# A change to a kernel

A Trainium2 kernel in raw Bass. Each change is traced through the code before it is run; then its result is given, and at the end why.

## The inputs

From the reference program:

~~~python
D_MODEL = 1024
BATCH = 1
SEQ = 512
DEPTH = 2
GRID_W = 64
CTX_LEN = 256
N_MIXERS = 2
GLA_HEADS = 4
GLA_DK = D_MODEL // 2
GLA_DV = D_MODEL
GLA_DK_HEAD = GLA_DK // GLA_HEADS
GLA_DV_HEAD = GLA_DV // GLA_HEADS
GLA_LOW_RANK = 16
GLA_GATE_NORM = 16.0
GLA_CHUNK = 64
ROPE_BASE = 10000.0
NA_HEADS = 16
NA_HEAD_DIM = D_MODEL // NA_HEADS
NA_KH = 8
NA_KW = 16
D_FF = 2816
CONV_W = 3
EPS = 1e-6
BLOCK = 128
MLA_HEADS = 8
MLA_NOPE = 64
MLA_ROPE = 32
MLA_V = 64
MLA_Q_RANK = 384
MLA_KV_RANK = 256
SB_HEADS = 8
SB_DIM = 64
RET_HEADS = 8
RET_DK = 64
RET_DV = 64
BRANCH_WIDTH = 512
N_BRANCH = 3
D_FF_2 = 4 * D_MODEL
IN_SIZES = (MLA_Q_RANK, MLA_KV_RANK, MLA_ROPE,
            SB_HEADS * SB_DIM, SB_HEADS * SB_DIM, SB_HEADS * SB_DIM,
            RET_HEADS * RET_DK, RET_HEADS * RET_DK, RET_HEADS * RET_DV, RET_HEADS * RET_DV,
            N_BRANCH * D_MODEL)
D_IN = sum(IN_SIZES)
_drawn_inputs = setup_inputs
def setup_inputs(seed=0):
    out = dict(first_inputs(seed))
    for name, value in second_inputs(seed + 1).items():
        if name != "x":
            out[name + "_2"] = value
    return out
def setup_inputs(seed=0):
    import zlib
    import numpy as np
    out = dict(_drawn_inputs(seed))
    spreads = {}
    factors = {'norm1_g': 4.853,
     'norm2_g': 4.669,
     'ffn_conv_b': 7.171,
     'gla_a_b': 4.37,
     'gla_norm_g': 8.0,
     'na_rpb': 8.0,
     'norm_mix_g_2': 2.799,
     'mla_q_norm_g_2': 8.0,
     'mla_kv_norm_g_2': 8.0,
     'ret_norm_g_2': 6.805,
     'final_norm_g_2': 8.12,
     'norm_mlp_g_2': 5.118}
    for name, (base, spread) in spreads.items():
        noise = np.random.default_rng([zlib.crc32(name.encode()), seed]).standard_normal(out[name].shape)
        drawn = base * np.exp(spread * noise) if base else spread * noise
        out[name] = __import__('jax').numpy.asarray(drawn.astype(out[name].dtype))
    for name, factor in factors.items():
        out[name] = (out[name] * factor).astype(out[name].dtype)
    return out
~~~

## The kernel

This version passes the check below. Parts that the changes do not touch are left out, as marked.

~~~python
import itertools
import numpy as np
import concourse.bass as bass
from concourse import mybir
ALU = mybir.AluOpType
ACT = mybir.ActivationFunctionType
AX = mybir.AxisListType
F32 = mybir.dt.float32
F32R = mybir.dt.float32r
U8 = mybir.dt.uint8
I32 = mybir.dt.int32
D = 1024
T0, TC, TL = 768, 256, 512
FF = 2816
KB = 1024
# ... lines 16 to 22 left out
ONE = [(0, TL)]
TOK6 = [128 * i for i in range(6)]
TOK4 = [128 * i for i in range(4)]
class Line:
    def __init__(self, e, sem, at, real):
        self.e, self.sem, self.at, self.real, self.n, self.met, self.came = e, sem, at, real, 0, {}, {}
    def did(self, *name):
        self.n += 1
        self.at[name] = (self.sem, self.n)
        return self.sem
    def note(self, *name):
        self.at[name] = (self.sem, self.n)
    def lands(self, sem, *name):
        self.came[sem.name] = self.came.get(sem.name, 0) + 16
        self.at[name] = (sem, self.came[sem.name])
        return sem
    def wait_ge(self, *names):
        if not self.real:
            return
        most = {}
        for name in names:
            sem, value = self.at[name]
            if value > most.get(sem.name, (None, self.met.get(sem.name, 0)))[1]:
                most[sem.name] = (sem, value)
        for sem, value in most.values():
            self.e.wait_ge(sem, value)
            self.met[sem.name] = value
# ... lines 50 to 61 left out
def weight_plan():
    plan, side_at = [], []
    def S(name, idx, k0, kt, cols, banks):
        plan.append((name, idx, k0, kt, tuple(cols), sum(w for _, _, w in cols), tuple(banks)))
# ... lines 66 to 70 left out
    V = (0, 1, 2, 3, 4, 5)
# ... lines 72 to 77 left out
        for _ in range(n):
# ... lines 79 to 81 left out
        side = ada(fill)
        for half in range(2):
# ... lines 84 to 101 left out
    side = ada(FILL_IN)
    for ct in range(8):
# ... lines 104 to 113 left out
    for ct in range(8):
# ... lines 115 to 119 left out
    for ct in range(8):
# ... lines 121 to 123 left out
    for ct in range(8):
        S("na_w_qkv", (0,), 0, 8, plain(128 * ct), next(turn))
    turn = turns(8, 2)
    for ct in range(8, 16):
# ... lines 128 to 131 left out
    for ct in range(8):
# ... lines 133 to 136 left out
        for ct in range(5):
# ... lines 138 to 162 left out
        for ct in range(8):
# ... lines 164 to 169 left out
        for ct in range(8):
            S("w_out_2", (l,), 0, 8, plain(128 * ct), next(turn))
        turn = turns(8, 1)
        for half in range(2):
# ... lines 174 to 185 left out
        at = 0
# ... lines 187 to 226 left out
    for k, half, v in itertools.product(range(2), repeat=3):
# ... lines 228 to 257 left out
def build(nc, A, out):
    sm = small_layout()
    plan, side_at = weight_plan()
# ... lines 261 to 272 left out
    def at(name, shape, dt, off):
        return nc.alloc_sbuf_tensor_at(name, shape, dt, offset=BASE + int(off))
    def ring(name, n, off, shape=(128, TL), dt=F32):
        size = 4 * int(np.prod(shape[1:]))
        full = tuple(slice(None) for _ in shape)
        return [at(f"{name}{i}", list(shape), dt, off + size * i)[full] for i in range(n)]
    P0 = 46 * KB
    oC, oA, oX0, oV, oR, oT = (P0 + x * KB for x in (0, 24, 72, 96, 120, 144))
    SMT = at("small", [128, 448], F32, 0)
# ... lines 282 to 286 left out
    FIX = at("fix", [128, 256], F32, 4 * KB)
    IDENT, ONES = FIX[:, 0:128], FIX[:, 128:256]
    CS = at("cs", [128, 48], F32, 5 * KB)
# ... lines 290 to 293 left out
    PS = [nc.alloc_psum_tensor(f"ps{i}", [128, 512], F32)[:, :] for i in range(8)]
    X = at("x", [128, 8, T0], F32, oC)
    XT, CTX = A["x_t"].rearrange("(k p) t -> p k t", p=128), A["ctx_t"].rearrange("(k p) t -> p k t", p=128)
    def col(name, i=0):
        a, _ = sm[name]
        return SMT[:, a + i:a + i + 1]
# ... lines 300 to 326 left out
    NORM = [(ring(f"nrs{b}_", 1, oV + 8 * KB * b), ring(f"ntr{b}_", 3, oV + 2 * KB + 8 * KB * b)) for b in range(2)]
# ... lines 328 to 395 left out
    def lat(t, k):
        return t[:, k, TC:]
    BH = at("bh", [128, 8, TL], F32R, oA)
    BL = at("bl", [128, 8, TL], F32R, oA + 16 * KB)
    B = Buf(BH, BL)
    TAB = at("tab", [128, 4, TL], F32, oA + 32 * KB)
    C2 = at("c2", [128, 1024], F32, oA + 40 * KB)
# ... lines 403 to 412 stand in the diff
    CQ = at("cq", [128, 5, TL], F32, oX0 + 36 * KB)
    CH = at("ch", [128, 5, TL], F32R, oX0 + 16 * KB)
    CL = at("cl", [128, 5, TL], F32R, oX0 + 26 * KB)
    C = Buf(CH, CL)
    VM = at("vm", [128, 4, 512], F32, W)
    KR = at("kr", [128, TL], F32, W + 8 * KB)[:, :]
# ... lines 419 to 425 left out
    def sv(kt, h=None):
        if h is None:
            return X[:, 2 * kt:2 * kt + 2, 0:256]
        return X[:, 2 * kt + h // 4, 64 * (h % 4):64 * (h % 4) + 64]
# ... lines 430 to 448 left out
    UTMP = ring("utmp", 2, oX0 + 66 * KB)
    UH = at("uh", [128, 16, TL], F32R, oX0)
    UL = at("ul", [128, 16, TL], F32R, oX0 + 32 * KB)
    U = Buf(UH, UL)
    RL = ring("rl", 3, oX0 + 80 * KB)
# ... lines 454 to 459 stand in the diff
    def sb_block(rings, h, x):
# ... lines 461 to 471 left out
    def input_scaled(e, q, k):
        for r, v in enumerate("lc"):
            x, rs = X[:, k, 0:TC] if r else X[:, k, TC:], NORM[r][0][0][:, 0:(TL, TC)[r]]
            q.wait_ge(("rs", "g" + v), ("x_ctx",) if r else ("x_lat", k // 4), ("sq", "x", k, r))
            e.tensor_tensor(x, x, rs, ALU.mult).then_inc(q.did("xr", k, r))
    def fence(name):
        return [(name, n) for n in ("pe", "act", "dve", "pool")]
    def pe_program(q):
# ... lines 480 to 482 left out
        def chunk(name):
            i = next(count)
            assert plan[i][0] == name, (plan[i], name)
            return i
        def bank(b, *by):
            q.wait_ge(*emptied.get(b, ()))
            emptied[b] = by
            return PS[b]
        def lin(name, V, ready, segs, parts=((8, 0),)):
            ps, job = None, None
            for pi, (kt, x0) in enumerate(parts):
                i = chunk(name)
                if ps is None:
                    job = i + len(parts) - 1
                    ps = [PS[b] for b in plan[i][6]]
                q.wait_ge(("hi", i))
                for k in range(kt):
                    q.wait_ge(*ready(x0 + k))
                    for ti, (w, xs) in enumerate(((WHI, V.hi), (WHI, V.lo), (WLO, V.hi))):
                        if ti == 2:
                            q.wait_ge(("lo", i))
                        for si, (p, (c0, n)) in enumerate(zip(ps, segs)):
                            if pi == 0 and k == 0 and ti == 0:
                                bank(plan[i][6][si], ("ev", job, si))
                            m = e.matmul(p[:, 0:n], tiles(w, i)[:, k, :], xs[:, x0 + k, c0:c0 + n],
                                         start=pi == 0 and k == 0 and ti == 0, stop=i == job and k == kt - 1 and ti == 2,
                                         skip_group_check=True)
                m.then_inc(q.did("mm", i))
# ... lines 511 to 525 left out
        def lin_pair(names, V, ready, segs):
            js = [chunk(name) for name in names]
            ps = [[PS[b] for b in plan[i][6]] for i in js]
            for k in range(8):
                for i, p2 in zip(js, ps):
                    if k == 0:
                        for si, b in enumerate(plan[i][6]):
                            bank(b, ("ev", i, si))
                    q.wait_ge(("hi", i), *ready(k))
                    for ti, (w, xs) in enumerate(((WHI, V.hi), (WHI, V.lo), (WLO, V.hi))):
                        if ti == 2:
                            q.wait_ge(("lo", i))
                        for p, (c0, n) in zip(p2, segs):
                            m = e.matmul(p[:, 0:n], tiles(w, i)[:, k, :], xs[:, k, c0:c0 + n],
                                         start=k == 0 and ti == 0, stop=k == 7 and ti == 2, skip_group_check=True)
                    if k == 7:
                        m.then_inc(q.did("mm", i))
        def lin_tok(name, V, ready, chunks, tts, x0=0, beside=None):
            for g in range(chunks):
                i = chunk(name)
                if g == 0:
                    last = i + chunks - 1
                q.wait_ge(("hi", i), ("lo", i))
                for ti, (b, c0) in enumerate(zip(plan[i][6], tts)):
                    p = bank(b, ("ev", last, ti)) if g == 0 else PS[b]
                    for k in range(2):
                        q.wait_ge(*ready(x0 + 2 * g + k))
                        for pi, (w, xs) in enumerate(((WHI, V.hi), (WHI, V.lo), (WLO, V.hi))):
                            m = e.matmul(p, xs[:, x0 + 2 * g + k, c0:c0 + 128], tiles(w, i)[:, k, :],
                                         start=g == 0 and k == 0 and pi == 0,
                                         stop=g == chunks - 1 and k == 1 and pi == 2, skip_group_check=True)
                m.then_inc(q.did("mm", i))
                if beside:
                    beside()
        def square_sum(S, k, n, p, start, stop, r=0, buf=1):
            q.wait_ge(("sq", S, k, r), ("fix",))
            e.matmul(p[:, 0:n], ONES, SQ[buf][:, 0:n], start=start, stop=stop, skip_group_check=True
                     ).then_inc(q.did("sqmm", S, k, r))
        def stats_add(S, k, last, ctx=None):
            if last:
                p = bank(*stats_bank[S])
                q.wait_ge(("sqacc", S, last - 1) if last > 1 else ("sq", S, 0, 0), ("fix",))
                e.matmul(p, ONES, SQ[0], start=True, stop=False, skip_group_check=True).then_inc(q.did("sqmm", S, "acc"))
                square_sum(S, k, TL, p, False, True)
            if ctx is not None:
                if k == 0:
                    bank(7, ("ln", S, 1))
                square_sum(S, k, TC, PS[7], k == 0, k == 7, r=1)
        stats_bank = {}
        def with_stats(S, step, ctx=None, last=True):
            stats_bank[S] = (6, ("ln", S, 0))
            for ct in range(8):
                step(ct)
                if ct:
                    stats_add(S, ct - 1, None, ctx)
            if last:
                stats_add(S, 7, 7, ctx)
# ... lines 583 to 613 left out
        def beside(side, n=1):
# ... lines 615 to 659 left out
        side = ada_beside(FILL_IN)
# ... lines 661 to 663 left out
        for ct in range(2, 8):
# ... lines 665 to 673 left out
        for ct in range(8):
# ... lines 675 to 801 left out
        for _ in outputs(3):
# ... lines 803 to 818 left out
        def conv_ffn(i, segs, side, fill):
# ... lines 820 to 827 left out
            for half in range(2):
# ... lines 829 to 840 left out
                def out_ct(ct):
                    lin("ffn_w_out", YF, y_of, segs, ((8, 0), (3, 8)))
                    if half:
                        next(side, None)
                    else:
# ... lines 846 to 852 stand in the diff
                    q.note("fhalf", i)
# ... lines 854 to 856 left out
        lr = lambda k: [("nl", "nl", k)]
        lin_pair(["na_w_qkv", "na_w_qkv"], H, lr, [SEGL])
        for ct in range(2, 8):
            lin("na_w_qkv", H, lr, [SEGL])
        hr = h_ready("n")
        for ct in range(8, 16):
# ... lines 863 to 902 left out
        with_stats("na", lambda ct: lin("na_w_out", NY, lambda k: [("aol", "na", k)], ONE))
        def tables():
            q.note("end_tabs", "pe")
            for _ in range(4):
# ... lines 907 to 936 stand in the diff
                lin("mla_w_uq_2", C, cr, ONE, ((3, 0),))
                yield
                rotate(4 if g == 0 else 7, ("mq", l, g), PM, QR[g], ("mraw", l, g))
            def m_queries():
                lin("mla_w_uq_2", C, cr, ONE, ((3, 0),))
# ... lines 942 to 962 left out
            def m_values(n):
                j, i = MLA_ITEMS[n]
                o = bank(6, ("aol", f"mla{l}", j)) if i == 0 else PS[6]
                for c in range(i + 1):
                    q.wait_ge(("aT", l, n, 0), ("aT", l, n, 1), ("vm", l, c))
                    for b in range(2):
                        h = 2 * j + b
                        m = e.matmul(o[64 * b:64 * b + 64, 128 * i:128 * i + 128], VM[:, c, 64 * h:64 * h + 64],
                                     m_tile(MPT, n, b)[:, 128 * c:128 * c + 128], start=c == 0, stop=c == i,
                                     skip_group_check=True)
# ... lines 973 to 1116 left out
            last = last_tiles()
# ... lines 1118 to 1131 left out
            for half in range(2):
                for jj in range(16):
                    if half == 0 and jj < 2:
                        if jj:
                            lin_pair(["w_up_2", "w_up_2"], B, ur, ONE)
# ... lines 1137 to 1142 stand in the diff
                    with_stats(f"mlp{l}", down)
                else:
                    for ct in range(8):
                        down(ct)
                    q.note("uhalf", l)
        q.note("end_mlp2", "pe")
    def act_program(q):
# ... lines 1150 to 1153 left out
        last = [-1]
        def high_half():
            j = last[0] = next(made)
            q.wait_ge(("raw", j), *([("mm", j - NS)] if j >= NS else []), *([("gom", 3, 1, 1)] if 0 < j - CORE < 3 else []))
            e.activation(flat(WHI, j), raw(j), ACT.Copy).then_inc(q.did("hi", j))
        def chunk(name, held=0, until=N):
            i = next(count)
            assert plan[i][0] == name, (plan[i], name)
            while last[0] < min(i - held + LOOK, until - 1, N - 1):
                high_half()
            return i
        def ln_exp():
            if table[0] != "lnexp":
                e.preload_act_table_set("natural_log_exp_and_others")
                table[0] = "lnexp"
        def other_table(f):
            table[0] = f
        def norm_high(N_, stats, si, srcs, hi_of, mem, free, wid=D, bias=None, rbank=6):
            (rs,), tr = mem
            n = hi_of(0).shape[-1] if len(hi_of(0).shape) == 2 else TL
            ln_exp()
            q.wait_ge(("sqmm", stats, srcs - 1, si), ("small",), *free)
            e.activation(rs[:, 0:n], PS[rbank][:, 0:n], ACT.Ln, scale=1.0 / wid, bias=col("eps")
                         ).then_inc(q.did("ln", stats, si))
            q.wait_ge(("ln", stats, si))
            e.activation(rs[:, 0:n], rs[:, 0:n], ACT.Exp, scale=-0.5).then_inc(q.did("rs", N_))
            for k in range(srcs):
                t = tr[k % 3][:, 0:n]
                if len(hi_of(k).shape) == 3:
                    t = t.rearrange("p (r c) -> p r c", r=8)
                q.wait_ge(("nt", N_, k), *free)
                if bias is None:
                    e.activation(hi_of(k), t, ACT.Copy).then_inc(q.did("nh", N_, k))
                else:
                    e.activation(hi_of(k), t, ACT.Identity, bias=bias(k)).then_inc(q.did("nh", N_, k))
                if k:
                    yield
            yield
# ... lines 1192 to 1197 left out
        def square(S, k, r, src, buf, *ready):
            q.wait_ge(*ready)
            n = src.shape[-1]
            e.activation(SQ[buf][:, 0:n], src, ACT.Square).then_inc(q.did("sq", S, k, r))
        sq_by = [[], []]
# ... lines 1203 to 1210 left out
        def with_stats(S, step, ctx=False, high=None):
            def srcs(ct):
                own = [(lat(X, ct), [("x", S, ct, 0)])]
                return own + [(X[:, ct, 0:TC], [("x", S, ct, 1)])] if ctx else own
            for ct in range(8):
                step(ct)
                if ct:
                    stats_square(S, ct - 1, 7, srcs(ct - 1))
# ... lines 1219 to 1224 stand in the diff
        q.wait_ge(("cs_zero",))
        e.activation(CS[:, 0:16].rearrange("p (k v) -> p v k", v=2), SMT[:, ca:ca + 16].rearrange("p (v k) -> p v k", v=2),
                     ACT.Silu).then_inc(q.did("cs"))
        def input_squares(r, ks):
            for k in ks:
                q.wait_ge(*([("x_ctx",)] if r else [("x_lat", k // 4)]))
                e.activation(SQX[r][k], X[:, k, 0:TC] if r else lat(X, k), ACT.Square).then_inc(q.did("sq", "x", k, r))
        def input_rms(r):
            rs = NORM[r][0][0][:, 0:(TL, TC)[r]]
# ... lines 1234 to 1257 left out
        def evac_qk(i, ct):
            for si, (c0, n) in enumerate(HALF):
                q.wait_ge(("mm", i), *f0)
                e.activation((Qt if ct < 4 else Kt)[:, ct % 4, c0:c0 + n], PS[plan[i][6][si]][:, 0:n], ACT.Copy,
                             scale=128.0 ** -0.5 if ct < 4 else 1.0).then_inc(q.did("ev", i, si))
            q.note("qk", ct)
        pair = [chunk("gla_w_in", n) for n in range(2)]
        for ct, i in enumerate(pair):
            evac_qk(i, ct)
        for ct in range(2, 8):
# ... lines 1268 to 1299 left out
        for ct in range(8):
# ... lines 1301 to 1355 left out
        for _ in new:
# ... lines 1357 to 1391 left out
        for _ in outputs(3):
# ... lines 1393 to 1400 left out
        def conv_ffn(i, segs, mixer, side, fill):
# ... lines 1402 to 1405 left out
            else:
                for _ in norm_high("f1l", mixer, 0, 8, lambda k: lat(AH, k), FNORM[0], f + [("acol", 1, 1)],
                                   bias=lambda k: mod(1, 3, 0, k)):
# ... lines 1409 to 1425 left out
            for half in range(2):
# ... lines 1427 to 1436 left out
                def out_ct(ct):
# ... lines 1438 to 1446 stand in the diff
        conv_ffn(0, SEGS, "gla", iter(()), iter(()))
# ... lines 1448 to 1451 left out
        def n_norm(r, dst):
            for _ in norm_high("n" + "lc"[r], "ffn0", r, 8, dst, NNORM[r], f + [("acol", 1, 0)],
                               bias=lambda k: mod(1, 0, r, k), rbank=6 + r):
# ... lines 1455 to 1461 left out
        pair = [chunk("na_w_qkv", n) for n in range(2)]
        third = chunk("na_w_qkv")
        for ct, i in enumerate(pair + [third]):
# ... lines 1465 to 1468 left out
        for ct in range(3, 8):
            evac_q(chunk("na_w_qkv"), ct)
        for ct in range(8):
# ... lines 1472 to 1508 left out
        def tables():
            q.note("end_tabs", "act")
            for n in range(2):
# ... lines 1512 to 1517 left out
                e.activation(RR, RR, ACT.Abs).then_inc(q.did("rabs", n))
                q.wait_ge(("rabs", n))
                e.activation(TAB[:, 2 * n, :], RR, ACT.Sin, bias=col("hpi"), scale=-1.0).then_inc(q.did("cos", n))
                yield
        conv_ffn(1, [SEGL], "na", tables(), iter(()))
        def in_place(N_, stats, f):
            ln_exp()
            q.wait_ge(("sqmm", stats, 7, 0), *f)
            e.activation(PRS, PS[6], ACT.Ln, scale=1.0 / D, bias=col("eps")).then_inc(q.did("ln", stats, 0))
# ... lines 1527 to 1553 stand in the diff
                    stats_square(f"kv{l}", ct - 4, 1, [(CQ[:, ct - 1, :], [("cq", l, ct - 1)])])
                if ct == 4:
                    for _ in norm_high(f"q{l}", f"q{l}", 0, 3, lambda k: CH[:, k, :], BNORM, f, 384, rbank=6):
                        pass
            for _ in norm_high(f"kv{l}", f"kv{l}", 0, 2, lambda k: CH[:, 3 + k, :], BNORM, [("nl", f"q{l}", 2)], 256, rbank=7):
# ... lines 1559 to 1570 stand in the diff
                e.activation(QR[g], PS[7], ACT.Copy, scale=96.0 ** -0.5).then_inc(q.did("ev", i, 0))
                q.note("mraw", l, g)
            def m_queries(j):
                i = chunk("mla_w_uq_2")
                q.wait_ge(("mm", i), *(f2 if j < 2 else [("as", l, 4 * j - 5)]))
                e.activation(QN[j % 2], PS[7], ACT.Copy, scale=96.0 ** -0.5).then_inc(q.did("ev", i, 0))
# ... lines 1577 to 1607 left out
            for ti, b in enumerate(plan[i][6]):
                q.wait_ge(("mm", i), *f2)
                e.activation(VM[:, ti, :], PS[b], ACT.Copy).then_inc(q.did("ev", i, ti))
# ... lines 1611 to 1613 left out
            for n in range(16 + 4):
                if n >= 4:
                    m_values(n - 4)
                if n < 16:
# ... lines 1618 to 1623 stand in the diff
                    sb_keys(0)
                j, i = divmod(n, 4)
# ... lines 1626 to 1726 left out
            last_ = last_tiles()
# ... lines 1728 to 1748 left out
            def out_ct(ct):
# ... lines 1750 to 1762 left out
            pair = [chunk("w_up_2", n) for n in range(2)]
# ... lines 1764 to 1767 left out
            q.wait_ge(("sqmm", f"out{l}", 7, 0), ("small",), *f)
            e.activation(URS, PS[6], ACT.Ln, scale=1.0 / D, bias=col("eps")).then_inc(q.did("ln", f"out{l}", 0))
            q.wait_ge(("ln", f"out{l}", 0))
            e.activation(URS, URS, ACT.Exp, scale=-1.0).then_inc(q.did("urs", l))
            for half in range(2):
                for jj in range(0 if half else 2, 16):
                    evac_u(third if (half, jj) == (0, 2) else chunk("w_up_2"), jj, half)
# ... lines 1775 to 1782 stand in the diff
        q.note("end_mlp2", "act")
        in_place("fin2", "mlp1", fence("end_mlp2"))
    def dve_program(q):
        e = q.e
        count = itertools.count()
        last = [-1]
        def low_half():
            j = last[0] = last[0] + 1
            q.wait_ge(("hi", j), *([("mm", j - NS)] if j >= NS else []), *([("gom", 3, 1, 1)] if 0 < j - CORE < 3 else []))
            e.tensor_tensor(flat(WLO, j), raw(j), flat(WHI, j).bitcast(F32), ALU.subtract).then_inc(q.did("lo", j))
        def chunk(name, held=0, until=N):
            i = next(count)
            assert plan[i][0] == name, (plan[i], name)
            while last[0] < min(i - held + LOOK, until - 1, N - 1):
                low_half()
            return i
        def norm_low(N_, stats, srcs, x_of, scale, hi_of, lo_of, mem, free, bias=None):
# ... lines 1800 to 1807 left out
                    e.tensor_tensor(lo_of(k), tile(k), hi_of(k).bitcast(F32), ALU.subtract).then_inc(q.did("nl", N_, k))
# ... lines 1809 to 1849 left out
        def beside(side, n=1):
# ... lines 1851 to 1860 left out
            e.tensor_tensor(lat(AL, k), NORM[0][1][k % 3], lat(AH, k).bitcast(F32), ALU.subtract).then_inc(q.did("nl", "gl", k))
# ... lines 1862 to 1905 left out
        side = ada_beside(FILL_IN)
# ... lines 1907 to 1910 left out
        for ct in range(2, 8):
# ... lines 1912 to 1917 left out
        for _ in range(8):
# ... lines 1919 to 1921 left out
        for ct in range(8):
# ... lines 1923 to 2036 left out
        def add_res(S, ct, i, part, psi, c0, n, ev, *ready, perm=False):
# ... lines 2038 to 2041 left out
            q.wait_ge(("mm", ev[1]), ("mod", i, 2 * part + 1), *ready)
            e.scalar_tensor_tensor(x, p, mod(i, part, 0 if c0 >= TC else 1, ct), x, ALU.mult, ALU.add).then_inc(q.did(*ev))
            q.note("x", S, ct, ev[2])
        def gla_out(ct):
            i = chunk("gla_w_out")
            for si, (c0, n) in enumerate(SEGS):
                add_res("gla", ct, 0, 2, PS[plan[i][6][si]], c0, n, ("ev", i, si),
# ... lines 2049 to 2054 stand in the diff
            if i == 0:
                norm_two("f0", 0, 1, FNORM, f, lambda k, r: [("x", mixer, 7, 1)])
            else:
                for _ in norm_low("f1l", None, 8, lambda k: (lat(X, k), [("x", mixer, 7, 0)]),
# ... lines 2059 to 2081 left out
                    e.tensor_tensor(c, c, PS[plan[iv][6][si]][:, 0:w], ALU.mult).then_inc(q.did("ev", iv, si))
# ... lines 2083 to 2085 left out
            for half in range(2):
# ... lines 2087 to 2100 left out
                for ct in range(8):
                    chunk("ffn_w_out")
                    c = chunk("ffn_w_out")
# ... lines 2104 to 2112 stand in the diff
                scale_cols(1, 1)
        conv_ffn(0, SEGS, "gla", iter(()), ada_beside(FILL_FFN))
# ... lines 2115 to 2133 left out
        for _ in range(5 + 16):
# ... lines 2135 to 2164 left out
        for ct in range(8):
            i = chunk("na_w_out")
            add_res("na", ct, 1, 2, PS[plan[i][6][0]], TC, TL, ("ev", i, 0), perm=True)
        def tables():
# ... lines 2169 to 2174 left out
            for n, iname in enumerate(("inv_mla", "inv_ret")):
# ... lines 2176 to 2183 left out
                for s, (c, src) in enumerate(((-C1, ANG), (-C2_, RR), (-float(C3), RR))):
                    q.wait_ge(("tb", n, 2 + s))
                    e.scalar_tensor_tensor(RR, KKt, c, src, ALU.mult, ALU.add).then_inc(q.did("tb", n, 3 + s))
                q.wait_ge(("tb", n, 5))
                e.tensor_scalar(RR, RR, 3.1415925, -3.1415925, ALU.min, ALU.max).then_inc(q.did("ang", n))
# ... lines 2189 to 2192 left out
        def in_place(N_, S, gname):
            for k in range(8):
# ... lines 2195 to 2201 stand in the diff
        def add_x(S, ct, i):
            x = lat(X, ct)
            q.wait_ge(("mm", i))
            e.tensor_tensor(x, PS[plan[i][6][0]], x, ALU.add).then_inc(q.did("ev", i, 0))
            q.note("x", S, ct, 0)
# ... lines 2207 to 2221 stand in the diff
                                      BNORM, f):
                        pass
            for _ in norm_low(f"kv{l}", None, 2, lambda k: (CQ[:, 3 + k, :], [("cq", l, 3 + k)]),
                              lambda k: col("kv_norm", 2 * l + k), lambda k: CH[:, 3 + k, :], lambda k: CL[:, 3 + k, :],
                              BNORM, [("nl", f"q{l}", 2)]):
# ... lines 2227 to 2234 stand in the diff
            def m_rope(g):
                chunk("mla_w_uq_2")
# ... lines 2237 to 2239 left out
                e.tensor_tensor(QR[g], QR[g], TMP[0], ALU.add).then_inc(q.did("mq", l, g))
            def m_keys(j):
                i = chunk("mla_w_ukv_2")
                q.wait_ge(("mm", i), *(f2 if j < 2 else [("as", l, 4 * j - 5)]))
                e.tensor_copy(KN[j % 2], PS[plan[i][6][0]]).then_inc(q.did("ev", i, 0))
# ... lines 2245 to 2272 left out
            for n in range(16 + 4):
# ... lines 2274 to 2283 left out
                    next(rope, None)
                if j < 3 and i == 1:
# ... lines 2286 to 2291 stand in the diff
                for x, kts in enumerate(SBT):
                    w = sum(TL - 128 * kt for kt in kts)
# ... lines 2294 to 2325 left out
            def ret_rotate(j, n):
                name, dst, b = (("rq", RQ), ("rk", RK))[n] + (n if j else 6 + n,)
                free = f if j < 2 else [("rs", l, j - 2, 2)]
# ... lines 2329 to 2403 left out
                    e.tensor_tensor(o, PS[plan[i][6][0]], G[m % 2], ALU.mult).then_inc(q.did("ev", i, 0))
# ... lines 2405 to 2431 left out
                e.tensor_tensor(t, PS[plan[i][6][0]], URS, ALU.mult).then_inc(q.did("ev", i, 0))
# ... lines 2433 to 2441 left out
            for half in range(2):
                for jj in range(0 if half else 2, 16):
                    if (half, jj) != (0, 2):
                        chunk("w_up_2")
                    evac_u(jj, half)
# ... lines 2447 to 2458 stand in the diff
        for k in range(4, 8):
            input_scaled(e, q, k)
        q.note("end_norm0", "pool")
        for ct in range(8):
            x = (Qt if ct < 4 else Kt)[:, ct % 4, TC:]
            q.wait_ge(("ropemm", ct), ("cg",))
            e.tensor_tensor(x, x, COS, ALU.mult).then_inc(q.did("rcos", ct))
# ... lines 2466 to 2481 left out
        e.memset(X[:, 6, 0:256], 0.0).then_inc(q.did("nzero"))
        square_sums("na", 7)
# ... lines 2484 to 2490 stand in the diff
            e.tensor_tensor(src, src, cos, ALU.mult).then_inc(q.did("rotc", *name))
# ... lines 2492 to 2566 left out
        for _ in range(2):
            side()
        load(lat4(X, 0), XT[:, 0:4, :], "x_lat", 0)
        for _ in range(2):
            side()
        load(lat4(X, 4), XT[:, 4:8, :], "x_lat", 1)
        for _ in range(2):
            side()
        load(X[:, :, 0:TC], CTX, "x_ctx")
        for _ in range(6):
            side()
        weights(1)
        for _ in range(4):
# ... lines 2580 to 2657 left out
    plan, _ = weight_plan()
    flat = np.empty(sum(128 * c[3] * c[5] for c in plan), f)
    at = 0
    for name, idx, k0, kt, cols, w, _ in plan:
        W = srcs[name][idx]
# ... lines 2663 to 2675 left out
    sm = small_layout()
    small = np.zeros((128, sm["_n"]), f)
# ... lines 2678 to 2737 left out
~~~

## The check

Each version is built for the chip and then run in the instruction-level simulator with its race detector on. The run must end, and the outputs must be finite and agree with the reference within bounds. A version can fail by a data race, a semaphore race, a deadlock, NaN or inf, wrong values, a read of memory that it has not written, or a refusal by the build. The simulator fills memory that was never written with NaN and refuses most reads of bytes that still belong to an earlier tile.

## Change 1, to the kernel above

~~~diff
--- before.py
+++ after.py
@@ -403,10 +403,15 @@
     PM, PR, CAUSAL, STRICT, SNEG, NTRI, NONES, BONES = (C2[:, 128 * i:128 * i + 128] for i in range(8))
     COSM, SINM, COSR, SINR = (TAB[:, i, :] for i in range(4))
     GR = ring("gr2_", 2, oA + 44 * KB)
-    POSI = at("posi", [128, TL], I32, oA)
-    POSF, ANG, KKt, RR = ring("rt", 4, oA + 2 * KB)
-    PRS = at("prs", [128, TL], F32, oT)[:, :]
     W = oR
+    POSI = at("posi", [128, TL], I32, W + 30 * KB)
+    POSF, ANG, KKt, RR = ring("rt", 4, W + 32 * KB)
+    PRS, BRS = ring("prs", 2, oX0 + 44 * KB)
+    MS = ring("ms", 2, W + 22 * KB)
+    FG = at("fg", [128, 8], F32, 5 * KB + 704)
+    BRC = at("brc", [128, 8], F32, 5 * KB + 736)
+    SQF = [X[:, 2 * i:2 * i + 2, 0:256] for i in range(2)]
+    BTR = ring("bt", 2, oA + 44 * KB)
     BNORM = (ring("brs", 1, W + 18 * KB), ring("btr", 3, W + 20 * KB))
     YS = [Buf(at(f"y{n}h", [128, 4, TL], F32R, oX0 + 16 * KB * i), at(f"y{n}l", [128, 4, TL], F32R, oX0 + 16 * KB * i + 8 * KB))
           for i, n in enumerate("abc")]
@@ -454,6 +459,11 @@
     NA_ITEMS = [(j, i) for j in range(8) for i in range(4)]
     KIND = (0, 1, 1, 2)
     MLA_ITEMS = [(j, i) for j in range(4) for i in range(4)]
+    TABLE_STEPS = (1, 1, 2, 2, 1, 1, 0, 0)
+    def entry_gain(l, k):
+        return col("norm_mix", 8 + k) if l else FG[:, k:k + 1]
+    def halved(ap):
+        return ap.rearrange("p (a k) -> p a k", a=2)
     def sb_sp(h):
         a, b = SP1[2 * h % 4], SP1[(2 * h + 1) % 4]
         return {0: SP0[h % 2], 1: a, 2: b[:, 0:256], 3: b[:, 256:384]}
@@ -846,7 +856,7 @@
                         beside(fill, 2)
                 if half:
                     beside(fill)
-                    with_stats(S, out_ct, True if i == 0 else None)
+                    with_stats(S, out_ct, True if i == 0 else None, last=i == 0)
                 else:
                     for ct in range(8):
                         out_ct(ct)
@@ -907,30 +917,39 @@
                 yield
         conv_ffn(1, [SEGL], tables(), iter(()))
         q.note("end_block1", "pe")
-        for k in range(8):
-            if k == 0:
-                bank(7, ("ln", "x2", 0))
-            square_sum("x2", k, TL, PS[7], k == 0, k == 7, 0, k % 2)
         def rotate(b, name, P, src, *ready):
             p = bank(b, ("rot0", *name))
             q.wait_ge(*ready, ("c2",))
             e.matmul(p, P, src, start=True, stop=True, skip_group_check=True).then_inc(q.did("rotmm", *name))
         for l in range(2):
             q.note(f"end_mlp{l}", "pe")
-            br = lambda k: [("nl", f"b{l}", k)]
+            br, bu = lambda k: [("nl", f"b{l}", k)], lambda k: [("nl", f"bu{l}", k)]
             q.note(f"end_bnorm{l}", "pe")
             stats_bank[f"q{l}"] = (6, ("ln", f"q{l}", 0))
             stats_bank[f"kv{l}"] = (7, ("ln", f"kv{l}", 0))
-            lin_pair(["w_in_2", "w_in_2"], B, br, ONE)
-            stats_add(f"q{l}", 0, None)
+            lin_pair(["w_in_2", "w_in_2"], B, bu, ONE)
+            stats_add("mlp0" if l else "ffn1", 7, 7)
+            if l == 0:
+                p = bank(7, ("ms",))
+                q.wait_ge(("sqacc", "fin", 6))
+                e.matmul(halved(p), ONES, SQF[0], start=True, stop=False, skip_group_check=True)
+                q.wait_ge(("sqf", 7))
+                e.matmul(halved(p), ONES, SQF[1], start=False, stop=True, skip_group_check=True).then_inc(q.did("sqfmm"))
             for ct in range(2, 6):
-                lin("w_in_2", B, br, ONE)
+                lin("w_in_2", B, bu, ONE)
+                if ct == 3:
+                    p = bank(7, ("rc", l))
+                    q.wait_ge(("br", l))
+                    for t in range(4):
+                        m = e.matmul(p[:, 2 * t:2 * t + 2], BRS[:, 128 * t:128 * t + 128], IDENT[:, 0:2], start=True, stop=True,
+                                     skip_group_check=True)
+                    m.then_inc(q.did("rcmm", l))
                 if ct < 4:
                     stats_add(f"q{l}", ct - 1, 2 if ct == 3 else None)
                 else:
                     stats_add(f"kv{l}", ct - 4, 1 if ct == 5 else None)
             q.note(f"end_latent{l}", "pe")
-            lin_tok("w_in_2", B, br, 4, TOK4)
+            lin_tok("w_in_2", B, bu, 4, TOK4)
             rotate(6, ("kr", l), PM, KR, ("cq", l, 5))
             cr = lambda k: [("nl", f"q{l}", k) if k < 3 else ("nl", f"kv{l}", k - 3)]
             def m_rope(g):
@@ -1137,6 +1156,8 @@
                             stats_add(f"out{l}", 7, 7)
                         continue
                     lin("w_up_2", B, ur, ONE)
+                if half:
+                    q.note("upped", l)
                 def down(ct):
                     lin("w_down_2", U, lambda k: [("ul", l, half, k)], ONE, ((8, 0), (8, 8)))
                 if half:
@@ -1219,6 +1240,12 @@
             if high:
                 high(7)
             stats_square(S, 7, 7, srcs(7))
+        def entry_high(l, S, k, free):
+            q.wait_ge(("x", S, k, 0), ("fg",), *free)
+            e.activation(BH[:, k, :], lat(X, k), ACT.Copy, scale=entry_gain(l, k)).then_inc(q.did("nh", f"bu{l}", k))
+            if l == 0:
+                q.wait_ge(*([("sqacc", "fin", k - 1)] if k > 1 else []))
+                e.activation(SQF[k > 0], halved(lat(X, k)), ACT.Square, scale=col("final_g", k)).then_inc(q.did("sqf", k))
         ca = sm["c"][0]
         other_table("silu")
         q.wait_ge(("small",))
@@ -1438,9 +1465,12 @@
                     chunk("ffn_w_out")
                     chunk("ffn_w_out")
                     if half:
-                        next(side, None)
+                        for _ in range(TABLE_STEPS[ct]):
+                            next(side, None)
+                        if i and ct:
+                            entry_high(0, "ffn1", ct - 1, fence("end_tabs"))
                 if half:
-                    with_stats(f"ffn{i}", out_ct, i == 0)
+                    with_stats(f"ffn{i}", out_ct, i == 0, high=(lambda k: entry_high(0, "ffn1", k, [])) if i else None)
                 else:
                     for ct in range(8):
                         out_ct(ct)
@@ -1527,27 +1557,32 @@
             q.wait_ge(("ln", stats, 0))
             e.activation(PRS, PRS, ACT.Exp, scale=-0.5).then_inc(q.did("rs", N_))
         q.note("end_block1", "act")
-        in_place("fin1", "ffn1", fence("end_block1"))
-        for k in range(8):
-            square("x2", k, 0, lat(X, k), k % 2, *sq_by[k % 2], ("x", "x2", k))
-            sq_by[k % 2] = [("sqmm", "x2", k, 0)]
+        def entry_rms(l):
+            S = "mlp0" if l else "ffn1"
+            rs = BRS if l else PRS
+            ln_exp()
+            q.wait_ge(("sqmm", S, 7, 0), *f)
+            e.activation(rs, PS[6], ACT.Ln, scale=1.0 / D, bias=col("eps")).then_inc(q.did("ln", S, 0))
+            q.wait_ge(("ln", S, 0))
+            if l == 0:
+                e.activation(MS[0], rs, ACT.Exp, scale=-1.0).then_inc(q.did("ms0"))
+            e.activation(rs, rs, ACT.Exp, scale=-0.5).then_inc(q.did("br", 1) if l else q.did("prs"))
+            if l == 0:
+                q.wait_ge(("ms",))
+                e.activation(BRS, MS[1], ACT.Ln, scale=1.0 / D, bias=col("eps")).then_inc(q.did("br0"))
+                q.wait_ge(("br0",))
+                e.activation(BRS, BRS, ACT.Exp, scale=-0.5).then_inc(q.did("br1"))
         for l in range(2):
             q.note(f"end_mlp{l}", "act")
             f = fence(f"end_mlp{l}")
-            for _ in norm_high(f"b{l}", "mlp0" if l else "x2", 0, 8, lambda k: BH[:, k, :], BNORM, f, rbank=6 if l else 7):
-                pass
             q.note(f"end_bnorm{l}", "act")
             f = fence(f"end_bnorm{l}")
-            def evac_c(i, ct):
-                q.wait_ge(("mm", i), *f)
-                e.activation(CQ[:, ct, :] if ct < 5 else KR, PS[plan[i][6][0]], ACT.Copy).then_inc(q.did("ev", i, 0))
-                q.note("cq", l, ct)
-            pair = [chunk("w_in_2", n) for n in range(2)]
-            for ct, i in enumerate(pair):
-                evac_c(i, ct)
+            for n in range(2):
+                chunk("w_in_2", n)
+            entry_rms(l)
             stats_square(f"q{l}", 0, 2, [(CQ[:, 0, :], [("cq", l, 0)])])
             for ct in range(2, 6):
-                evac_c(chunk("w_in_2"), ct)
+                chunk("w_in_2")
                 if ct < 4:
                     stats_square(f"q{l}", ct - 1, 2, [(CQ[:, ct - 1, :], [("cq", l, ct - 1)])])
                 else:
@@ -1559,12 +1594,20 @@
                 pass
             q.note(f"end_latent{l}", "act")
             f2 = fence(f"end_latent{l}")
+            def b_high(i, k):
+                q.wait_ge(("nt", f"b{l}", k), ("mm", i))
+                e.activation(BH[:, k, :], BTR[k % 2], ACT.Copy).then_inc(q.did("nh", f"b{l}", k))
             for g in range(4):
                 i = chunk("w_in_2")
+                if g:
+                    b_high(i - 1, 2 * g - 2)
+                    b_high(i - 1, 2 * g - 1)
             for ti, b in enumerate(plan[i][6]):
-                q.wait_ge(("mm", i), *f)
-                e.activation(sv(ti), PS[b].rearrange("p (a k) -> p a k", a=2), ACT.Copy).then_inc(q.did("ev", i, ti))
+                q.wait_ge(("mm", i), ("rc", l), *f)
+                e.activation(sv(ti), halved(PS[b]), ACT.Copy, scale=BRC[:, 2 * ti:2 * ti + 1]).then_inc(q.did("ev", i, ti))
                 q.note("sv", l, ti)
+            b_high(i, 6)
+            sv_last = i
             def m_rope(g):
                 i = chunk("mla_w_uq_2")
                 q.wait_ge(("mm", i), *f2)
@@ -1618,6 +1661,8 @@
                     m_weights(n)
                 if 0 <= n - 2 < 16:
                     m_turn(n - 2)
+                if n == 2:
+                    b_high(sv_last, 7)
                 if n == 16:
                     sb_queries(0)
                 if n == 17:
@@ -1775,8 +1820,10 @@
                 def down(ct):
                     chunk("w_down_2")
                     chunk("w_down_2")
+                    if half and l == 0 and ct:
+                        entry_high(1, "mlp0", ct - 1, [("upped", 0)])
                 if half:
-                    with_stats(f"mlp{l}", down)
+                    with_stats(f"mlp{l}", down, high=None if l else lambda k: entry_high(1, "mlp0", k, []))
                 else:
                     for ct in range(8):
                         down(ct)
@@ -2049,6 +2096,13 @@
                         ("x2_ctx", ct // 4) if si else ("x2_lat", ct // 4))
         for ct in range(8):
             gla_out(ct)
+        def entry_low(l, k):
+            q.wait_ge(("nh", f"bu{l}", k))
+            e.scalar_tensor_tensor(BL[:, k, :], lat(X, k), entry_gain(l, k), BH[:, k, :].bitcast(F32), ALU.mult, ALU.subtract
+                                   ).then_inc(q.did("nl", f"bu{l}", k))
+        q.wait_ge(("small",))
+        e.tensor_tensor(FG[:, :], SMT[:, sm["final_g"][0]:sm["final_g"][0] + 8], SMT[:, sm["norm_mix"][0]:sm["norm_mix"][0] + 8],
+                        ALU.mult).then_inc(q.did("fg"))
         def conv_ffn(i, segs, mixer, side, fill):
             q.note(f"end_mix{i}", "dve")
             f = fence(f"end_mix{i}")
@@ -2104,9 +2158,14 @@
                     for si, (c0, w) in enumerate(segs):
                         add_res(f"ffn{i}" if half else f"ffnh{i}", ct, i, 5, PS[plan[c][6][si]], c0, w, ("ev", c, si))
                     if half:
-                        next(side, None)
+                        for _ in range(TABLE_STEPS[ct]):
+                            next(side, None)
+                        if i and ct:
+                            entry_low(0, ct - 1)
                     else:
                         beside(fill, 2)
+            if i == 1:
+                entry_low(0, 7)
             if i == 0:
                 beside(fill)
                 scale_cols(1, 0)
@@ -2195,7 +2254,6 @@
                 q.wait_ge(("rs", N_))
                 e.scalar_tensor_tensor(lat(X, k), lat(X, k), col(gname, k), PRS, ALU.mult, ALU.mult).then_inc(q.did("x", S, k))
         q.note("end_block1", "dve")
-        in_place("fin1", "x2", "final_g")
         def rotate(b, name, src, cos, sin, tmp, *free):
             q.wait_ge(("rotmm", *name), ("cos", 1), *free)
             e.tensor_tensor(tmp, PS[b], sin, ALU.mult).then_inc(q.did("rot0", *name))
@@ -2207,15 +2265,25 @@
         for l in range(2):
             q.note(f"end_mlp{l}", "dve")
             f = fence(f"end_mlp{l}")
-            for _ in norm_low(f"b{l}", None, 8, lambda k: (lat(X, k), []), lambda k: col("norm_mix", 8 * l + k),
-                              lambda k: BH[:, k, :], lambda k: BL[:, k, :], BNORM, f):
-                pass
             q.note(f"end_bnorm{l}", "dve")
             f = fence(f"end_bnorm{l}")
-            for n in range(2):
-                chunk("w_in_2", n)
+            def evac_c(i, ct):
+                q.wait_ge(("mm", i), ("br", l), *f)
+                e.tensor_tensor(CQ[:, ct, :] if ct < 5 else KR, PS[plan[i][6][0]], BRS, ALU.mult).then_inc(q.did("ev", i, 0))
+                q.note("cq", l, ct)
+            pair = [chunk("w_in_2", n) for n in range(2)]
+            if l == 0:
+                q.wait_ge(("sqfmm",), ("ms0",))
+                e.tensor_tensor(MS[1], PS[7], MS[0], ALU.mult).then_inc(q.did("ms"))
+                q.wait_ge(("br1",), ("prs",))
+                e.tensor_tensor(BRS, BRS, PRS, ALU.mult).then_inc(q.did("br", 0))
+            for ct, i in enumerate(pair):
+                evac_c(i, ct)
             for ct in range(2, 6):
-                chunk("w_in_2")
+                evac_c(chunk("w_in_2"), ct)
+                if ct == 3:
+                    q.wait_ge(("rcmm", l))
+                    e.tensor_copy(BRC[:, :], PS[7][:, 0:8]).then_inc(q.did("rc", l))
                 if ct == 4:
                     for _ in norm_low(f"q{l}", None, 3, lambda k: (CQ[:, k, :], [("cq", l, k)]),
                                       lambda k: col("q_norm", 3 * l + k), lambda k: CH[:, k, :], lambda k: CL[:, k, :],
@@ -2227,8 +2295,22 @@
                 pass
             q.note(f"end_latent{l}", "dve")
             f2 = fence(f"end_latent{l}")
-            for _ in range(4):
+            def b_low(k):
+                q.wait_ge(("br", l), *([("nl", f"b{l}", k - 2)] if k >= 2 else []))
+                e.scalar_tensor_tensor(BTR[k % 2], lat(X, k), entry_gain(l, k), BRS, ALU.mult, ALU.mult
+                                       ).then_inc(q.did("nt", f"b{l}", k))
+                if k:
+                    b_rest(k - 1)
+            def b_rest(k):
+                q.wait_ge(("nh", f"b{l}", k))
+                e.tensor_tensor(BL[:, k, :], BTR[k % 2], BH[:, k, :].bitcast(F32), ALU.subtract
+                                ).then_inc(q.did("nl", f"b{l}", k))
+            for g in range(4):
                 chunk("w_in_2")
+                if g:
+                    b_low(2 * g - 2)
+                    b_low(2 * g - 1)
+            b_low(6)
             rotate(6, ("kr", l), KR, COSM, SINM, TMP[1], *f2)
             q.wait_ge(("rot0", "kr", l), ("rotc", "kr", l))
             e.tensor_tensor(KR, KR, TMP[1], ALU.add).then_inc(q.did("kr", l))
@@ -2286,6 +2368,14 @@
                     m_keys(j + 1)
                 if j < 3 and i == 2:
                     chunk("mla_w_uq_2")
+                if n == 1:
+                    b_low(7)
+                if n == 2:
+                    b_rest(7)
+                if l == 0 and 4 <= n < 12:
+                    q.wait_ge(("nt", "b0", n - 4))
+                    e.scalar_tensor_tensor(lat(X, n - 4), lat(X, n - 4), col("final_g", n - 4), PRS, ALU.mult, ALU.mult
+                                           ).then_inc(q.did("x", "x2", n - 4))
             q.note(f"end_mla{l}", "dve")
             f = fence(f"end_mla{l}")
             def sb_scores(h):
@@ -2447,12 +2537,19 @@
                 for ct in range(8):
                     chunk("w_down_2")
                     add_down(f"mlp{l}" if half else f"mlph{l}", ct, chunk("w_down_2"), 8 * half + ct)
+                    if half and l == 0 and ct:
+                        entry_low(1, ct - 1)
+            if l == 0:
+                entry_low(1, 7)
         q.note("end_mlp2", "dve")
         in_place("fin2", "out", "final_norm")
     def pool_program(q):
         e = q.e
-        def square_sums(S, last_):
+        def square_sums(S, last_, fin=False):
             for k in range(1, last_):
+                if fin:
+                    q.wait_ge(("sqf", k), ("sqf", 0), *([("sqacc", "fin", k - 1)] if k > 1 else []))
+                    e.tensor_tensor(SQF[0], SQF[0], SQF[1], ALU.add).then_inc(q.did("sqacc", "fin", k))
                 q.wait_ge(("sq", S, k, 0), ("sq", S, 0, 0), *([("sqacc", S, k - 1)] if k > 1 else []))
                 e.tensor_tensor(SQ[0], SQ[0], SQ[1], ALU.add).then_inc(q.did("sqacc", S, k))
         e.memset(CS[:, :], 0.0).then_inc(q.did("cs_zero"))
@@ -2484,7 +2581,7 @@
         q.note("end_mix1", "pool")
         pads(1)
         q.note("end_tabs", "pool")
-        square_sums("ffn1", 7)
+        square_sums("ffn1", 7, True)
         q.note("end_block1", "pool")
         def rotate(name, src, cos):
             q.wait_ge(("rotmm", *name), ("cos", 1))
~~~

### Trace

1. Hunks in order.
- Buffers: POSI and the four `rt` tiles move to W+30 KB onward. PRS and a new BRS become `ring("prs", 2, oX0 + 44 * KB)`. MS sits at W+22 KB, FG and BRC near 5 KB, SQF in X columns 0:256, and BTR at oA+44 KB.
- `TABLE_STEPS`, `entry_gain`, `halved`: helpers.
- PE: ffn1 uses `last=i == 0`; the x2 square sums go. `w_in_2` reads "bu" operands; late sums use banks 6 and 7; "rcmm" goes to bank 7; "upped" is noted.
- ACT: `entry_high`, `entry_rms` and `b_high` arrive. `evac_c`, the "fin1" `in_place` and the b norm leave.
- DVE: `fg`, `entry_low`, `evac_c`, `b_low`, `b_rest` and a late update of X in the MLA loop arrive; the "fin1" `in_place` leaves.
- Pool: `square_sums(..., True)` also folds SQF.

2. The new early writer of BH and BL comes first. `entry_high(0, "ffn1", ct - 1, fence("end_tabs"))` first runs at ct=1, k=0. Could BH[0] land on live bytes? POSI and the `rt` ring used oA and now sit elsewhere. The fence names all four engines' "end_tabs" notes; the act and pe notes stand at the head of `tables()`, whose first step comes at ct=0 (on ACT through `TABLE_STEPS[0]` = 1), so the names precede the use. `entry_low(0, k)` waits for `("nh", "bu0", k)`, and the last trip, k=7, is `entry_low(0, 7)` after the loop. What else lives under oA in this FFN is partly left out.

3. The step count: 1+1+2+2+1+1 = 8 steps. The PE generator shows four yields and the ACT loop has two trips with part left out; `next(side, None)` tolerates exhaustion, so surplus calls do nothing. Whether every generator ends within eight is not printed in full.

4. SQF chain. Trip k=0 writes SQF[0] and signals `sqf` 0. Trip k=1 writes SQF[1] with an empty extra list. Trip k=2 waits for `("sqacc", "fin", 1)`, so Pool has consumed SQF[1]. Trip k=7 waits for fold 6; Pool's range stops at 6, and PE adds SQF[1] after `("sqf", 7)`. The fold order closes. Later, `sv` writes the same X columns; its wait `("rc", 0)` follows DVE's `br` 0, which follows `("sqfmm",)`, so the readers are finished.

5. Deadlock around `entry_rms(0)`: ACT waits for the ffn1 sum in bank 6, then makes `ms0`, `prs`, and waits for `ms`. DVE waits for `sqfmm` and `ms0`, then makes `ms`, then waits for `br1` and `prs`. PE issues both sums straight after `lin_pair`, with no need of DVE's evacuation of that pair; `bank(7, ("ms",))` waits for what empties that bank of its earlier owner, and sets `ms` as the wait of the next owner. No cycle appears in the printed lines.

6. Arithmetic of the two norms. PRS = rsqrt(mean x²). MS[0] = exp(−ln(mean+eps)), i.e. PRS². MS[1] = sum of (x·g)² times that; BRS = rsqrt of its mean, then times PRS. The gain in FG is `final_g*norm_mix`, so column scaling by BRS after the linear product is right. For tokens on partitions, `BRS[:, 128t:128t+128]` against `IDENT[:, 0:2]` yields BRS of token m in column 2t, and the scale uses `BRC[:, 2 * ti:2 * ti + 1]`. That agrees, because the ONES matmul makes BRS equal on all partitions.

7. Operands: DVE multiplies `PS[...]` by BRS, one PSUM input, within the one-PSUM-input limit the Trainium skill's PSUM page gives. `scale=entry_gain(l, k)` is a [128,1] pointer, which its ScalarE page allows.

8. Address of PRS and lifetime. PRS = oX0+44 KB to oX0+46 KB (one [128,512] F32 tile is 2 KB per partition); BRS = oX0+46 KB to 48 KB. Who else owns those bytes while PRS is needed? `CQ = at("cq", [128, 5, TL], F32, oX0 + 36 * KB)`: five tiles of 2 KB, so tiles start at 36, 38, 40, 42 and 44 KB, ending at 46 KB. CQ[:, 4, :] is exactly PRS. CH (16 to 26 KB) and CL (26 to 36 KB) do not touch it, and BRS begins just past CQ.

9. Is CQ[:, 4, :] written in between? DVE's `for ct in range(2, 6)` calls `evac_c`, and `CQ[:, ct, :] if ct < 5 else KR` writes CQ[:, 4, :] at ct=4, layer 0. The kv norm reads it as `CQ[:, 3 + k, :]`, k=1, so the tile is in real use. PRS was made earlier by `q.did("prs")` and read once by `e.tensor_tensor(BRS, BRS, PRS, ALU.mult)` before ct=0; that use is intact.

10. Is PRS read after that? Yes: in the MLA loop, `if l == 0 and 4 <= n < 12:` DVE runs `scalar_tensor_tensor(lat(X, n - 4), lat(X, n - 4), col("final_g", n - 4), PRS, ALU.mult, ALU.mult)`, eight trips, n=4 (k=0), n=8 (k=4), n=11 (k=7). No printed line rewrites PRS between ct=4 and n=4. Each residual tile is multiplied by a latent column block of CQ instead of the reciprocal RMS.

11. Would it be reported as a race instead? ACT's PRS write is ordered before DVE's read by `("prs",)`. BRS is then signalled as `br` 0, and `evac_c` waits for `("br", l)` before writing CQ[:, 4, :], so that overwrite follows the read. The late reads are DVE's own, after the kv norm waited for `("cq", 0, 4)`. Every pair is ordered, the memory has been written, and the data are finite; raw allocations at fixed offsets overlap elsewhere here too (SQF in X). So the damage is silent.

12. Remaining places. `b_low(k)` reads X raw before the update at n−4=k, which waits `("nt", "b0", k)`; it uses BRS, whose bytes are intact. BH overwrite by `b_high(i - 1, 2g-2)` waits for `("mm", i-1)`, the chunk that read those two tiles; BL follows through `nh`. BTR[k%2] is reused only after `("nl", ..., k-2)`. In layer 1 PRS is not read until "fin2" rewrites it.

13. Does the corruption reach the output? Layer 0's residual is lat(X); later `add_x` adds onto it, and layer 1 and the final norm read it. The latent tile varies by partition and sign, so a final norm cannot undo it. Forecast: finite but wrong outputs, certain on every schedule. Left-out sharing of oA or the W region could hide a race, but nothing printed shows one.

Verdict before the run: it gives wrong values (chance of passing: 4 in 100).

### Result

The version read memory that it had not written, or went out of bounds.

~~~text
RuntimeError: Attempt to read data for sbuf tensor prs0_198 (id: 155) accessed memory that's potentially conflicting with
  - cq_216 (line 274, 
~~~

## Trying a fix

Steps 8 to 10 found this fault: the refused read of `prs0_198` is the MLA loop's, and `cq_216` holds those bytes. The message is cut after "line 274,". PRS needs bytes untouched through n=11; tile 3 of `yal`, likely MLA output, is filled last, while BRS is clear.

~~~diff
--- before.py
+++ after.py
@@ -407,5 +407,6 @@
     POSI = at("posi", [128, TL], I32, W + 30 * KB)
     POSF, ANG, KKt, RR = ring("rt", 4, W + 32 * KB)
-    PRS, BRS = ring("prs", 2, oX0 + 44 * KB)
+    PRS = at("prs", [128, TL], F32, oX0 + 14 * KB)[:, :]
+    BRS = at("brs_in", [128, TL], F32, oX0 + 46 * KB)[:, :]
     MS = ring("ms", 2, W + 22 * KB)
     FG = at("fg", [128, 8], F32, 5 * KB + 704)
~~~

PRS at oX0+14 to 16 KB lies below CH, CL and CQ, so the latent evacuations leave it whole. BRS keeps its address. The last tile of `yal` is likely written only after MLA item 15, well past n=11, behind later DVE work. Both PRS writes follow fences. The risk is a left-out MLA buffer in the first 16 KB of oX0, or a second fault later in the run. Chance of passing: 77 in 100.

The patched version deadlocked.

~~~text
DeadlockException: Deadlock detected!
simulate(): machine quiescent with 41 timeline(s) still parked — deadlock:
  core 0 I-10020: parked on SemWait { wait: SyncWait { sync_type: semaphore, id: 101, ant_name: Some("act_done"), wait_mode: sem_ge_imm, wait_value: Some(1572), wait_reg: None }, receive_overhead_ns: 11 }
  core 0 I-11550: parked on SemWait { wait: SyncWait { sync_type: semaphore, id: 101, ant_name: Some("act_done"), wait_mode: sem_ge_imm, wait_value: Some(1576), wait_reg: None }, receive_overhead_ns: 35 }
  core 0 I-11553: parked on DeviceAcquire { device: Engine { engine: Pool, component: WAIT_STAGE }, role: OTHER, parts: DeviceParts { mask: 65535, mode: 0 } }
  core 0 I-1342: parked on SemWait { wait: SyncWait { sync_type: semaphore, id: 102, ant_name: Some("dve_done"), wait_mode: sem_ge_imm, wait_value: Some(1843), wait_reg: None }, receive_overhead_ns: 0 }
[cut]
~~~

### A second try, on top of the first

The run shows no trace of the refused `prs0_198` read; another fault now shows. The printed, cut message gives waits for `act_done` at 1572 and 1576 and for `dve_done` at 1843, naming no code lines. PE's unchanged `with_stats(f"mlp{l}", down)` already closes the mlp0 sum; the added `stats_add("mlp0" if l else "ffn1", 7, 7)` closes it again. Its `bank(6, ...)` then waits for `("ln", "mlp0", 0)`. ACT makes that in `entry_rms(1)` after waiting for `("sqmm", "mlp0", 7, 0)`, whose recorded count is likely the second closing's, since `did` overwrites a name. Each side waits for the other. The repair must close mlp0 once, after `lin_pair`, as ffn1 does with `last=i == 0`, while mlp1, which has no later closing, keeps its own.

~~~diff
--- before.py
+++ after.py
@@ -1163,5 +1163,5 @@
                     lin("w_down_2", U, lambda k: [("ul", l, half, k)], ONE, ((8, 0), (8, 8)))
                 if half:
-                    with_stats(f"mlp{l}", down)
+                    with_stats(f"mlp{l}", down, last=l == 1)
                 else:
                     for ct in range(8):
~~~

With `last` false for layer 0, bank 6 takes the mlp0 sum once, so its only `sqmm` needs no `ln` of the same sum and `entry_rms(1)` can go on. Layer 1 still closes mlp1 for "fin2". The remaining risk is a later fault that the deadlock hid, or a left-out buffer of layer 1 over PRS or BRS; the parked counts alone do not exclude another cycle. Chance of passing: 83 in 100.

The patched version passed the check.

The run confirms the patched version on the simulator, not on a chip: both faults are cured and change 1 keeps its late X update and late sums. The second patch mends a fault that the change brought in through PE's unchanged `with_stats` line. The first try guessed at left-out lines in calling `yal` MLA output, filled last; the pass fits that but does not show it.

## Why change 1 failed

Two rules decide. The check refuses most reads through one tensor of bytes that another tensor has since written, even when every access is ordered; its description and the first message support this. Before the change PRS stood at oT, clear of CQ, and "fin1" used it before any `w_in_2` evacuation.

The second rule: a second closing must not wait for a reader that itself waits for that second closing. Here it asked for the bank that `ln` frees, while ACT's `ln` waited for the `sqmm` count that the second closing had recorded over the first. Before the change only `with_stats` closed mlp0.

A chip would be harmed by the first fault too. By the code both names are the same bytes, so the residual would be multiplied by latent values (not run).

The trace in hindsight. Steps 8 to 10 reached the first fault; step 11 went wrong in naming how it fails, and the forecast of step 13 and the verdict rest on it. Step 11 said "raw allocations at fixed offsets overlap elsewhere here too (SQF in X). So the damage is silent." SQF is a view of the tensor X, not a second allocation, so it was no precedent. The check's own text speaks of refusing a read of bytes that still belong to an earlier tile, and PRS and CQ are separate `at(...)` tensors; the late PRS read had no PRS write after CQ's.

Step 5's "No cycle appears in the printed lines" followed layer 0 only. The printed `with_stats(f"mlp{l}", down)` on PE and the added `stats_add` of layer 1 were enough to find the deadlock. The run of the first patch deadlocked, and the patched version, which changes only that call further, passed.

To carry over. When a change places a new tile inside another allocation's byte range and reads it late, list the other tensor's writes to the new tile's own bytes before that last read; if one intervenes, expect this checker to refuse the read even though semaphores order everything. When a change moves the closing of a sum, check for every layer that the old closing is gone, or that the reader of the first closing does not wait for the second.
